# A change to a kernel

A Trainium2 kernel in raw Bass. Each change is traced through the code before it is run; then its result is given, and at the end why.

## The inputs

From the reference program:

~~~python
D_MODEL = 1024
BATCH = 1
SEQ = 512
DEPTH = 2
DEC_BATCH = 1
DEC_SEQ = 32
PAST_LEN = 256
CHUNK = 64
Q_BLOCK = 128
EPS = 1e-6
H_A = 8
A_NOPE = 64
A_ROPE = 32
A_V = 64
Q_LORA = 384
KV_LORA = 256
ROPE_THETA = 10000.0
H_B = 8
D_B = 64
H_C = 8
D_C = 64
H_IDX = 8
D_IDX = 64
TOPK_MAX = 256
NUM_BUCKETS = 32
MAX_DISTANCE = 256
N_BRANCH = 3
MIX_W = 512
D_FF = 2816
IN_SPLITS = (Q_LORA, KV_LORA, A_ROPE,
             H_B * D_B, H_B * D_B, H_B * D_B,
             H_C * D_C, D_C, D_C, H_IDX * D_IDX, D_IDX, H_IDX,
             D_MODEL, D_MODEL, D_MODEL)
IN_OFFSETS = tuple(int(o) for o in np.cumsum(IN_SPLITS)[:-1])
N_IN = int(sum(IN_SPLITS))
kernel_name = 'hybrid_mla_stickbreak_dsa_stream'
_drawn_inputs = setup_inputs
def setup_inputs(seed: int = 0) -> dict:
    key = jax.random.key(seed)
    ks = jax.random.split(key, 24)
    def nrm(k, shape, scale):
        return jax.random.normal(k, shape, jnp.float32) * scale
    def gain(k, shape):
        return 1.0 + 0.02 * jax.random.normal(k, shape, jnp.float32)
    return {
        'x_prompt': nrm(ks[0], (BATCH, SEQ, D_MODEL), 1.0),
        'x_sample': nrm(ks[1], (DEC_BATCH, DEC_SEQ, D_MODEL), 1.0),
        'cache_mla_ckv': nrm(ks[2], (DEPTH, DEC_BATCH, PAST_LEN, KV_LORA), 1.0),
        'cache_mla_krope': nrm(ks[3], (DEPTH, DEC_BATCH, PAST_LEN, A_ROPE), 1.0),
        'cache_sb_k': nrm(ks[4], (DEPTH, DEC_BATCH, PAST_LEN, H_B, D_B), 1.0),
        'cache_sb_v': nrm(ks[5], (DEPTH, DEC_BATCH, PAST_LEN, H_B, D_B), 1.0),
        'cache_dsa_k': nrm(ks[6], (DEPTH, DEC_BATCH, PAST_LEN, D_C), 1.0),
        'cache_dsa_v': nrm(ks[7], (DEPTH, DEC_BATCH, PAST_LEN, D_C), 1.0),
        'cache_dsa_kidx': nrm(ks[8], (DEPTH, DEC_BATCH, PAST_LEN, D_IDX), 1.0),
        'rel_bias': nrm(ks[9], (NUM_BUCKETS, H_C), 0.3),
        'ffn_pre_gain': gain(ks[10], (DEPTH, 2, D_MODEL)),
        'w_ffn_up': nrm(ks[11], (DEPTH, 2, D_MODEL, 2 * D_FF), D_MODEL ** -0.5),
        'w_ffn_down': nrm(ks[12], (DEPTH, 2, D_FF, D_MODEL), D_FF ** -0.5),
        'ffn_post_gain': gain(ks[13], (DEPTH, 2, D_MODEL)),
        'mix_pre_gain': gain(ks[14], (DEPTH, D_MODEL)),
        'w_in': nrm(ks[15], (DEPTH, D_MODEL, N_IN), D_MODEL ** -0.5),
        'mla_q_norm': gain(ks[16], (DEPTH, Q_LORA)),
        'w_mla_uq': nrm(ks[17], (DEPTH, Q_LORA, H_A * (A_NOPE + A_ROPE)), Q_LORA ** -0.5),
        'mla_kv_norm': gain(ks[18], (DEPTH, KV_LORA)),
        'w_mla_ukv': nrm(ks[19], (DEPTH, KV_LORA, H_A * (A_NOPE + A_V)), KV_LORA ** -0.5),
        'w_branch': nrm(ks[20], (DEPTH, N_BRANCH, MIX_W, D_MODEL), MIX_W ** -0.5),
        'w_o': nrm(ks[21], (DEPTH, D_MODEL, D_MODEL), D_MODEL ** -0.5),
        'mix_post_gain': gain(ks[22], (DEPTH, D_MODEL)),
    }
def setup_inputs(seed=0):
    import zlib
    import numpy as np
    out = dict(_drawn_inputs(seed))
    spreads = {}
    factors = {'mla_q_norm': 6.367, 'mla_kv_norm': 2.973}
    for name, (base, spread) in spreads.items():
        noise = np.random.default_rng([zlib.crc32(name.encode()), seed]).standard_normal(out[name].shape)
        drawn = base * np.exp(spread * noise) if base else spread * noise
        out[name] = __import__('jax').numpy.asarray(drawn.astype(out[name].dtype))
    for name, factor in factors.items():
        out[name] = (out[name] * factor).astype(out[name].dtype)
    return out
~~~

## The kernel

This version passes the check below. Parts that the changes do not touch are left out, as marked.

~~~python
import math
from contextlib import ExitStack
import numpy as np
import concourse.bass as bass
from concourse import mybir
F32 = mybir.dt.float32
F32R = mybir.dt.float32r
BF16 = mybir.dt.bfloat16
ALU = mybir.AluOpType
ACT = mybir.ActivationFunctionType
AX_X = mybir.AxisListType.X
P = 128
DEPTH, D, D_FF = 2, 1024, 2816
SEQ, NEW, PAST = 512, 32, 256
TOK = SEQ + NEW
HALF = TOK // 2
NKEY = SEQ + PAST + NEW
KEY_NEW = SEQ + PAST
CHUNK, QB = 64, 128
NBLK = SEQ // QB
H, DH, ROPE = 8, 64, 32
Q_LORA, KV_LORA = 384, 256
MIX = H * DH
KD, KF = D // P, D_FF // P
# ... lines 25 to 30 left out
SCALE_A = (64 + 32) ** -0.5
SCALE_C = DH ** -0.5
SCALE_I = DH ** -0.5 * H ** -0.5
NREL = 640
W_S = PAST + NEW
SLOT = 2048
NSLOT = 4
# ... lines 38 to 50 left out
T_A, T_M, T_B = 0, T_FFN, T_FFN + T_MIX
NORMS = {"pre_a": (0, 0, 8), "post_a": (1, 8, 8), "mix": (2, 16, 8), "q": (3, 24, 3), "kv": (4, 27, 2),
# ... lines 53 to 60 stand in the diff
N_BU = N_BP + 3
MASK_AT = [0, 128, 384, 768, 1280]
MASK_W = [128, 256, 384, 512, W_S]
ACC_AT = {1: 1024, 2: 1280, 4: 1664, 3: 2176}
def mixer_tiles():
    t = ["kI"] + [f"qI{i}" for i in range(4)] + ["kC", "vw", "v0", "v1"]
    t += [f"qC{i}" for i in range(4)] + ["kr", "krs"] + [f"ql{i}" for i in range(KQ)] + [f"kv{i}" for i in range(KKV)]
# ... lines 68 to 73 left out
FILLS = [[(0, 16), (16, 32), (32, 48), (48, 60), (60, 72)]] * 6 + [[(0, 24), (24, 48), (48, 60), (60, 72)]] * 2
FILL = [(n, a, b) for n, spans in enumerate(FILLS) for a, b in spans]
# ... lines 76 to 78 left out
MIX_CHUNKS = ([("w_in", i, 2048, TILES[2 * i + 1]) for i in range(3)]
# ... lines 80 to 85 left out
IN_PIECES = ([(i // 2, (i % 2) * 1024, 1024) for i in range(6)]
# ... lines 87 to 91 left out
def build(nc, d):
    with ExitStack() as ctx:
        def sb(name, shape, dt=F32):
            return ctx.enter_context(nc.sbuf_tensor(name, shape, dt))
        def sem(name):
            return ctx.enter_context(nc.semaphore(name))
        PS = ctx.enter_context(nc.psum_tensor("PS", [P, 8, 512], F32))
# ... lines 99 to 103 left out
        ring = sb("ring", [P, NSLOT, SLOT])
        ring_r = nc.alloc_sbuf_tensor_at("ring_r", [P, NSLOT, SLOT], F32R, offset=ring_at)
        cst = sb("cst", [P, 6, P])
        ropes = sb("ropes", [P, 2, TOK])
        gain = sb("gain", [P, DEPTH, N_SQ])
        sq = sb("sq", [P, 2, TOK])
        rstd = sb("rstd", [P, TOK])
# ... lines 111 to 121 stand in the diff
        def region_r(name, at, *shape):
            return nc.alloc_sbuf_tensor_at(name, [P, *shape], F32R, offset=arena_at + 4 * at)
        def region(at, *shape):
            n = int(np.prod(shape))
            v = arena[:, at:at + n]
            if len(shape) == 2:
                v = v.rearrange("p (a b) -> p a b", a=shape[0])
            return v
# ... lines 130 to 140 left out
        kC = region(4032, NKEY)
        qC = region(4832, 4, TOK)
        qB = region(7008, 4, TOK)
        kB = region(9184, 4, NKEY)
        kr = region(12384, NKEY)
        msk = arena[:, 13536:13536 + 784].bitcast(BF16)
# ... lines 147 to 157 left out
        vw_f = region(22296, SEQ + P)
        kr_raw = region(22296, 2, TOK)
        sb_s = region(17552, 2, 1664)
        sb_a = region(20880, 2, 1280)
        sb_s3 = region(28952, 2, 512)
        sb_e = [sq[:, :, 0:512], region(27928, 2, 512)]
        VA = region(0, 7, 512)
# ... lines 165 to 173 stand in the diff
        onehot = region(NREL, NREL)
        relb = region(2 * NREL, H)
        ident_b, sb_mask_b, chunk_mask_b = (
            nc.alloc_sbuf_tensor_at(name, [P, P], BF16, offset=arena_at + 4 * at)
            for name, at in (("ident_b", 13184), ("sb_mask_b", 13312), ("chunk_mask_b", 27800)))
        o_l = [region_r(f"o_l{b}", at, 4, TOK) for b, at in enumerate((21272, 7008, 4832))]
# ... lines 180 to 182 left out
        y_m = region(4832, KD, TOK)
        gate_t, mt = sq[:, 1, :], rstd[:]
        merged = xT
        S = {n: sem(n) for n in (
            "consts_in", "x_in", "gain_in", "table_out", "table_in", "xnew", "hready", "sq_ready", "sq_used",
# ... lines 188 to 194 stand in the diff
        vacated = [sem("tile_vacated0"), sem("tile_vacated1")]
        loaded = [sem(f"slot_loaded{i}") for i in range(NSLOT)]
        blk = ctx.enter_context(nc.Block())
        def alone(eng):
            eng.nop(nofuse=True)
# ... lines 200 to 215 left out
            return sb_a[:, :, at:at + P * (i + 1)] if u < N_BP else sb_a[:, :, P * (u - N_BP):P * (u - N_BP) + P]
        def turn_of(name):
# ... lines 218 to 240 stand in the diff
            sp.dma_start(xT[:], d["x"]).then_inc(S["x_in"], 16)
            sp.dma_start(cst[:], d["cst"]).then_inc(S["consts_in"], 16)
            sp.dma_start(gain[:], d["gains"]).then_inc(S["gain_in"], 16)
            def load(src, n, ch):
                slot = ch % NSLOT
                sp.dma_start(ring[:, slot, 0:n], src).then_inc(loaded[slot], 16)
# ... lines 247 to 275 left out
            def mixer(l):
                sp.wait_ge(S["xnew"], l * 24 + 16)
                sp.dma_start(d["xs"], xT[:]).then_inc(S["x_saved"], 16)
                for k in range(CH_MIX):
# ... lines 280 to 289 left out
                    if k + NSLOT < CH_MIX:
                        name, i, n, _ = MIX_CHUNKS[k + NSLOT]
# ... lines 292 to 305 left out
        def _(pool):
# ... lines 307 to 311 left out
                return bass.AP(d["t5"].tensor, h * P * NREL + c0 + P - 1, [[NREL - 1, rows], [1, n]])
# ... lines 313 to 324 left out
            for l in range(DEPTH):
# ... lines 326 to 343 left out
                def row(name, src, out="rows_out"):
                    dst = d[name][bass.ds(l, 1)]
                    dst = dst.rearrange("l p a b -> p (l a) b" if len(src.shape) == 3 else "l p a b -> p (l a b)")
# ... lines 347 to 386 left out
                pool.wait_ge(S["sb_out"], l * 5 + 5)
# ... lines 388 to 393 left out
                for h in range(4):
                    pool.dma_start(T5[:, h, :], toeplitz(h, P, 0, 512)).then_inc(S[t5_sem(h)], 16)
                for h in range(H):
                    j, g = h % 4, h // 4
                    pool.dma_start(T5s[32 * j:32 * j + 32, g, :], toeplitz(h, NEW, 128, W_S)).then_inc(S["t5s_in"], 16)
# ... lines 399 to 402 left out
                pool.wait_ge(S["branch_out"], l * N_PAIR + 5 + 2)
                split(0, qAn, 2)
                for m in range(KD, 2 * KD):
                    if m > KD:
                        gate_low(m)
# ... lines 408 to 414 stand in the diff
                for m in range(2 * KD, N_MERGE):
                    gate_low(m)
                    branch_low(m)
                for n, (ch, at, m) in enumerate(OUT_PIECES):
# ... lines 419 to 423 left out
        def _(pe):
            mm = nc.tensor.matmul
            pe.sem_inc(vacated[0], 2)
# ... lines 427 to 435 stand in the diff
            pe.sem_inc(S["sb_pv"], 1)
            pe.wait_ge(S["table_in"], 32)
            for c in range(2):
                last = mm(PS[0:H, c, 0:320], relb[0:32, :], onehot[0:32, 320 * c:320 * c + 320], start=True, stop=True)
# ... lines 440 to 455 left out
            def square_sum(l, norm, k):
                j, q0, K = NORMS[norm]
                if k == 0 and norm != "kv":
                    pe.wait_ge(S["root"], l * N_NORM + j + 1)
                pe.wait_ge(S["sq_ready"], l * N_SQ + q0 + k + 1)
                if norm == "kv" and k == 0:
                    pe.wait_ge(S["idx_rel"], l * 32 + 34)
# ... lines 463 to 466 left out
            def sum_partitions(l, norm):
                j, q0, K = NORMS[norm]
# ... lines 469 to 476 left out
            def split_product(l, u, piece, hs, w_l, x_h, x_l, first=True, last=True, buf=piece_m):
                K = len(x_h)
# ... lines 479 to 699 left out
            def branch_b(l):
                nb, npv = l * N_BU, l * (N_BP + 1)
                rows = (NEW, P, P)
                def scores(u):
                    bank = pair_bank(u)
                    pe.wait_ge(S["sb_a_ready"], nb + u + 1)
                    if u < N_BP:
                        hp, j = u // 4, 3 - u % 4
                        w = SEQ - P * j
                        for e in range(2):
                            mm(PS[:, bank + e, 0:w], kB[64 * e:64 * e + 64, hp, P * j:P * j + P], qB[64 * e:64 * e + 64, hp, P * j:SEQ],
                               start=True, stop=False, skip_group_check=True)
                        if u == 0:
                            pe.wait_ge(S["masks_ready"], l * 3 + 3)
                        for e in range(2):
                            ins = mm(PS[:, bank + e, 0:P], ident_b[:], sb_mask_b[:], start=False, stop=True, skip_group_check=True)
                    else:
                        kt = 2 - (u - N_BP)
                        m, k0 = rows[u - N_BP], SEQ + P * kt
                        for h in range(H):
                            r = 64 * (h % 2)
                            ins = mm(PS[0:m, bank + h % 2, 32 * (h // 2):32 * (h // 2) + 32], kB[r:r + 64, h // 2, k0:k0 + m],
                                     qB[r:r + 64, h // 2, SEQ:TOK], start=h < 2, stop=kt != 2, skip_group_check=True)
                        if kt == 2:
                            for e in range(2):
                                for j in range(4):
                                    ins = mm(PS[0:m, bank + e, 32 * j:32 * j + 32], ident[0:NEW, 0:NEW], sb_mask[0:NEW, 0:NEW],
                                             start=False, stop=True, skip_group_check=True)
                    ins.then_inc(S["sb_done"], 1)
                def cumulate(u):
                    bank = pair_bank(u)
# ... lines 731 to 740 left out
                    else:
                        m = rows[u - N_BP]
                        alone(pe)
                        for e in range(2):
                            for v in range(N_BP, u):
                                m2 = rows[v - N_BP]
                                mm(PS[0:m, bank + e, 0:P], neg_ones[0:m2, 0:m], soft_plus(v)[0:m2, e, :], start=False, stop=False,
                                   skip_group_check=True)
                            ins = mm(PS[0:m, bank + e, 0:P], neg_tri[0:m, 0:m], soft_plus(u)[0:m, e, :], start=False, stop=True,
                                     skip_group_check=True)
                    ins.then_inc(S["sb_cum"], 1)
                def values(u):
                    hp, i = u // 4, u % 4
                    j = 3 - i
                    pe.wait_ge(S["sb_a_ready"], nb + u + 4)
                    if i == 0 and hp >= 2:
                        pe.wait_ge(S["sb_out"], l * 5 + hp - 1)
                    for e in range(2):
                        h = 2 * hp + e
                        ins = mm(PS[64 * e:64 * e + 64, 4 + hp % 2, P * j:SEQ], VB[:, j, DH * h:DH * h + DH], stick_weights(u)[:, e, :],
                                 start=i == 0, stop=i == 3, skip_group_check=True)
                    ins.then_inc(S["sb_pv"], 1)
# ... lines 763 to 772 left out
                pe.wait_ge(S["sb_out"], l * 5 + 3)
                alone(pe)
            def sample_values(l):
                rows = (NEW, P, P)
                for hp in range(N_HP):
                    for u in (N_BU - 1, N_BU - 2, N_BU - 3):
                        m, kt = rows[u - N_BP], 2 - (u - N_BP)
                        for e in range(2):
                            h, r = 2 * hp + e, 64 * e
                            ins = mm(PS[r:r + 64, 4, 32 * hp:32 * hp + 32], VB[0:m, 4 + kt, DH * h:DH * h + DH],
                                     stick_weights(u)[0:m, e, 32 * hp:32 * hp + 32],
                                     start=u == N_BU - 1, stop=u == N_BP, skip_group_check=True)
# ... lines 785 to 822 stand in the diff
                            else:
# ... lines 824 to 882 stand in the diff
                        pe.wait_ge(S["br_out"], l * N_MERGE + m + 1)
# ... lines 884 to 889 stand in the diff
                ffn(l, T_B, CH_B, PC_B, "pre_b", "post_b", 16)
        N_ACT = 70
        @blk.scalar
        def _(act):
            A = nc.scalar.activation
# ... lines 895 to 897 left out
            A(topw_tab[0:H, :].rearrange("p (a b) -> p a b", a=2), PS[0:H, 0:2, 0:320], ACT.Copy).then_inc(S["tab_sb"], 1)
            act.wait_ge(S["init_ready"], 1)
            def square(l, norm, k, src, scale=1.0):
                act.wait_ge(S["sq_used"], l * N_SQ + NORMS[norm][1] + k + 1)
                b = (k + (norm == "kv")) % 2
                A(sq[:, b, :] if len(src.shape) == 2 else sq[:, b, :].rearrange("p (a b) -> p a b", a=2),
                  src, ACT.Square, scale=scale).then_inc(S["sq_ready"], 1)
            def root(l, norm, dst=rstd[:], bank=4):
                j, q0, K = NORMS[norm]
                act.wait_ge(S["sq_used"], l * N_SQ + q0 + K + 2)
                A(dst.rearrange("p (a b) -> p a b", a=2), PS[:, bank:bank + 2, 0:HALF], ACT.Sqrt, scale=1.0 / (K * P),
                  bias=eps_c[:]).then_inc(S["root"], 1)
# ... lines 910 to 1086 left out
            def gate(l, m):
                act.wait_ge(S["gate_done"], l * N_MERGE + m + 1)
                act.wait_ge(S["br_out"], l * N_MERGE + m + 1)
                u = 3 if m < 2 * KD else 0
                A(gate_t.rearrange("p (a b) -> p a b", a=2), unit(u)[:, :, 0:HALF], ACT.Tanh, scale=0.5).then_inc(S["gate_out"], 1)
                if m + 1 < N_MERGE:
                    high(CH_M + 21 + m, 0, 0, 0, 1024, l)
                else:
                    high(CH_M + OUT_PIECES[0][0], 0, 0, OUT_PIECES[0][1], OUT_PIECES[0][2], l)
            def branch(l, m):
                act.wait_ge(S["br_done"], l * N_MERGE + m + 1)
                if m + 1 < N_MERGE:
                    high(CH_M + 21 + m, 0, 1, 1024, 512, l)
                else:
                    high(CH_M + OUT_PIECES[1][0], 0, 1, OUT_PIECES[1][1], OUT_PIECES[1][2], l)
            def branch_b(l):
# ... lines 1103 to 1108 left out
                def soft(u):
# ... lines 1110 to 1114 left out
                    A(e, PS[0:m, pair_bank(u):pair_bank(u) + 2, 0:w], ACT.Abs).then_inc(S["act_step"], 1)
                    act.wait_ge(S["act_step"], st + 2 * u + 1)
                    A(e, e, ACT.Exp, scale=-1.0).then_inc(S["act_step"], 1)
                    act.wait_ge(S["act_step"], st + 2 * u + 2)
                    A(e, e, ACT.Ln, bias=1.0).then_inc(S["sb_soft"], 1)
                def weights(u):
# ... lines 1121 to 1124 left out
                    A(stick_weights(u)[0:m], PS[0:m, pair_bank(u):pair_bank(u) + 2, 0:w], ACT.Exp).then_inc(S["sb_a_ready"], 1)
                def out_pair(p):
                    act.wait_ge(S["sb_pv"], npv + 4 * p + 5)
                    A(qB[:, p, 0:SEQ], PS[:, 4 + p % 2, :], ACT.Copy).then_inc(S["sb_out"], 1)
                for v in range(N_BU + 2):
                    if v >= 2:
                        weights(v - 2)
                    if v < N_BU:
                        soft(v)
# ... lines 1134 to 1184 stand in the diff
                mixer(l)
                ffn(l, T_B, CH_B, "pre_b", "post_b", 2)
        N_DVE = [None]
        @blk.vector
        def _(dve):
# ... lines 1190 to 1192 left out
            dve.sem_inc(S["xnew"], 8)
# ... lines 1194 to 1197 left out
            def link(l, ins):
                count[0] += 1
                ins.then_inc(S["dve_step"], 1)
                dve.wait_ge(S["dve_step"], l * per + count[0])
                alone(dve)
            def invert(l, norm, r=rstd[:]):
                j = NORMS[norm][0]
                dve.wait_ge(S["root"], l * N_NORM + j + 2)
                V.reciprocal(r, r).then_inc(S["inv"], 1)
# ... lines 1207 to 1223 left out
            def post_norm(l, norm, y, half, n_y, then=None):
                c0 = NORMS[norm][1]
                for k in range(KD - 1):
# ... lines 1227 to 1229 left out
                    ins = V.tensor_tensor(rstd[:], rstd[:], sq[:, k % 2, :], ALU.add) if k else V.tensor_copy(rstd[:], sq[:, 0, :])
                    ins.then_inc(S["sq_used"], 1)
                invert(l, norm)
                def scale(k):
                    V.scalar_tensor_tensor(out=y[:, k, :], in0=y[:, k, :], scalar=g_of(l, c0 + k), in1=rstd[:],
                                           op0=ALU.mult, op1=ALU.mult).then_inc(S["yscaled"], 1)
                def add(k):
# ... lines 1237 to 1294 left out
                            V.tensor_scalar(a, rel[:, i % 2, 0:w], wI[:, s, h:h + 1], None, ALU.mult).then_inc(S["idx_acc"], 1)
# ... lines 1296 to 1343 left out
            def merge(l, m):
                halves = lambda v: v.rearrange("p (a b) -> p a b", a=2)
                ph, n = m // KD, m % KD
                if m == 0:
                    dve.wait_ge(S["x_saved"], 16 * (l + 1))
                dve.wait_ge(S["gate_out"], l * N_MERGE + m + 2)
                dve.wait_ge(S["br_done"], l * N_MERGE + m + 1)
                V.scalar_tensor_tensor(out=halves(merged[:, n, :] if ph == 0 else mt), in0=halves(gate_t), scalar=1.0,
                                       in1=unit(3 if ph < 2 else 1)[:, :, 0:HALF], op0=ALU.add, op1=ALU.mult).then_inc(S["br_out"], 1)
                if ph == 0:
                    return
                dve.wait_ge(S["br_out"], l * N_MERGE + m + 2)
                if ph == 1:
                    V.tensor_tensor(merged[:, n, :], merged[:, n, :], mt, ALU.add).then_inc(S["merge_step"], 1)
                    dve.wait_ge(S["merge_step"], l * 3 * KD + n + 1)
                    return
                V.tensor_tensor(merged_h[:, n, :], merged[:, n, :], mt, ALU.add).then_inc(S["merge_step"], 1)
                V.tensor_tensor(mt, merged[:, n, :], mt, ALU.add).then_inc(S["merge_step"], 1)
                dve.wait_ge(S["merge_step"], l * 3 * KD + KD + 2 * n + 2)
                V.tensor_tensor(merged_l[:, n, :], mt, merged_h[:, n, :].bitcast(F32), ALU.subtract).then_inc(S["merge_ready"], 1)
                dve.wait_ge(S["merge_ready"], l * KD + n + 1)
            def select_round(l, s, r):
                w, k = MASK_W[s], (TOPK if s < 4 else TOPK_S)
                src = acc[:, ACC_AT[s]:ACC_AT[s] + w] if r == 0 else topw[:, 0:w]
# ... lines 1368 to 1388 left out
            def rotate_keys(l):
# ... lines 1390 to 1393 left out
                V.tensor_tensor(rope_t, kr_raw[:, 0, :], ropes[:, 0, :], ALU.mult).then_inc(S["rope_step"], 1)
                dve.wait_ge(S["rope_step"], l * 3 + 1)
                for a, b, c in ((0, SEQ, 0), (KEY_NEW, NKEY, SEQ)):
                    V.tensor_tensor(kr[:, a:b], rope_t[:, c:c + b - a], kr_raw[:, 1, c:c + b - a], ALU.add).then_inc(S["rope_step"], 1)
                dve.wait_ge(S["rope_step"], l * 3 + 3)
            def branch_b(l):
# ... lines 1400 to 1404 left out
                for u in range(N_BU):
# ... lines 1406 to 1409 left out
                    V.scalar_tensor_tensor(out=soft_plus(u)[0:m], in0=PS[0:m, pair_bank(u):pair_bank(u) + 2, 0:w], scalar=0.0,
                                           in1=sb_e[u % 2][0:m, :, 0:w], op0=ALU.max, op1=ALU.add).then_inc(S["sb_sp_ready"], 1)
                    if u < N_BP and u % 4 in (1, 2):
# ... lines 1413 to 1417 left out
                        V.tensor_tensor(later_keys(u % 4 + 1), soft_plus(u), before, ALU.add).then_inc(S["sb_later"], 1)
                    if u < N_BP:
# ... lines 1420 to 1472 stand in the diff
                count[0] = 0
                ffn(l, T_A, "pre_a", "post_a", 0, None)
                mixer(l)
# ... lines 1476 to 1482 stand in the diff
    n = np.abs(rel)
# ... lines 1484 to 1504 left out
def kernel(**inputs):
# ... lines 1506 to 1508 left out
    L = DEPTH
    onehot, cst, ropes = shape_constants()
    at = np.concatenate([[0], np.cumsum([384, 256, 32, 512, 512, 512, 512, 64, 64, 512, 64, 8, 1024, 1024, 1024])])
# ... lines 1512 to 1515 left out
    cols = np.concatenate([part["ki"], part["ki"], part["qi"], part["kc"], part["kc"], part["qc"],
# ... lines 1517 to 1519 left out
    def tiles(w, n):
# ... lines 1521 to 1568 left out
    outs = {"y": (P, KD, TOK), "o_kr": (L, ROPE, TOK),
# ... lines 1570 to 1576 stand in the diff
    dram["xs"] = nc.dram_tensor("x_spill", (P, KD, TOK), F32, kind="Internal").ap()
    dram["t5"] = nc.dram_tensor("t5_by_distance", (H, P, NREL), F32, kind="Internal").ap()
    build(nc, dram)
    r = {k: _run_out for k, _run_out in _run(nc, [arrays], core_ids=[0]).results[0].items()}
    o = {k: r[f"out_{k}"] for k in outs}
# ... lines 1582 to 1592 left out
~~~

## The check

Each version is built for the chip and then run in the instruction-level simulator with its race detector on. The run must end, and the outputs must be finite and agree with the reference within bounds. A version can fail by a data race, a semaphore race, a deadlock, NaN or inf, wrong values, a read of memory that it has not written, or a refusal by the build. The simulator fills memory that was never written with NaN and refuses most reads of bytes that still belong to an earlier tile.

## Change 1, to the kernel above

~~~diff
--- before.py
+++ after.py
@@ -53,8 +53,8 @@
          "mix_post": (5, 29, 8), "pre_b": (6, 37, 8), "post_b": (7, 45, 8)}
 N_NORM, N_SQ = 8, 53
 LAG = 5
-UNITS = [(p, s, e) for p in range(4) for s in range(NBLK) for e in range(2)] + [(4, 4, 0), (4, 4, 1)]
-N_UNIT = 2 * len(UNITS)
+STEPS = [(p, s) for p in range(4) for s in range(NBLK)] + [(4, 4)]
+N_STEP = len(STEPS)
 N_PAIR = 10
 N_HP = 4
 N_BP = N_HP * NBLK
@@ -111,11 +111,11 @@
         eps_c = sb("eps_c", [P, 1])
         m8 = sb("m8", [P, 8])
         cnt = sb("cnt", [P, 4])
-        mx = sb("mx", [P, 2])
-        nbias = sb("nbias", [P, 2])
-        sums = sb("sums", [P, 2, 8])
-        rinv = sb("rinv", [P, 2, 8])
-        ARENA = 32328
+        mx = sb("mx", [P, 2, 2])
+        nbias = sb("nbias", [P, 2, 2])
+        sums = sb("sums", [P, 2, 2])
+        rinv = sb("rinv", [P, 2, 4])
+        ARENA = 34376
         arena_at = nc.sbuf_base
         arena = sb("arena", [P, ARENA])
         ones, neg_ones, neg_tri, ident, sb_mask, chunk_mask = (cst[:, i, :] for i in range(6))
@@ -165,9 +165,8 @@
         kA = region(9184, 4, NKEY)
         qAr = region(20184, 2, TOK)
         qAn = region(21272, 4, TOK)
-        prob = region(14320, 2, 512)
-        probT = region(15344, 2, 512)
-        OT = region(16368, 2, 512)
+        probs = [region(14320, 2, 512), region(30280, 2, 512)]
+        probT = [region(15344, 2, 512), region(16368, 2, 512)]
         T5 = region(17552, 4, 512)
         T5s = region(19600, 2, W_S)
         topw_tab = region(28288, NREL)
@@ -188,7 +187,7 @@
             "root", "inv", "yscaled", "cache_in", "rows_out", "y_out", "idx_done", "idx_rel", "idx_acc",
             "sel_ready", "lat_ready", "rope_step", "qr_ready", "dve_step", "act_step", "sb_done", "sb_soft",
             "sb_sp_ready", "sb_cum", "sb_later", "sb_a_ready", "sb_pv", "sb_out", "s_done", "bias_ready", "probs_ready",
-            "pt_done", "pt_copied", "pv_done", "heads_normed", "ot_done", "branch_out", "t5_in01", "t5_in2", "t5_in3", "t5s_in",
+            "pt_done", "pt_copied", "pv_done", "rinv_ready", "norm_ready", "branch_out", "t5_in01", "t5_in2", "t5_in3", "t5s_in",
             "merge_ready", "merge_step", "gate_done", "gate_out", "br_done", "br_out", "x_saved", "x_back", "init_ready", "tab_ps", "tab_sb", "u_norm", "u_high",
             "w_high", "w_low", "half_read", "gate_step", "v_step", "split", "split_c", "vw_turned", "rows_ki", "silu_done", "ropes_in", "masks_ready")}
         done = [sem("tile_done0"), sem("tile_done1")]
@@ -218,23 +217,21 @@
             return T_M + TILE[name] // 2
         def keys(s):
             return (SEQ, W_S) if s == 4 else (0, QB * (s + 1))
-        def score_bank(c, i):
-            return (len(UNITS) * c + i) % 2
-        def probs(c, i):
-            j = (len(UNITS) * c + i) % 3
-            return prob[:, j, :] if j < 2 else sq[:, 0, 0:512]
+        def step_of(l, c, q):
+            return (2 * l + c) * N_STEP + q
         def key_tiles(s):
             k0, w = keys(s)
             return [(k0 + 128 * t, min(128, w - 128 * t), 128 * t, (4 + t) if s == 4 else t)
                     for t in range((w + 127) // 128)]
-        def copy_probs(eng, copy, n0, i):
-            eng.wait_ge(S["pt_done"], n0 + i + 4)
-            eng.wait_ge(S["pv_done"], n0 + i + 1)
-            tiles = key_tiles(UNITS[i][1])
-            full = [t for t in tiles if t[1] == P]
-            ins = copy(probT[:, i % 2, 0:P * len(full)], PS[:, 2 + i % 2, 0:P * len(full)])
-            for _, m, at, _ in tiles[len(full):]:
-                ins = copy(probT[0:m, i % 2, at:at + P], PS[0:m, 2 + i % 2, at:at + P])
+        def copy_probs(eng, copy, l, c, q):
+            n, b = step_of(l, c, q), step_of(l, c, q) % 2
+            eng.wait_ge(S["pt_done"], n + 3)
+            eng.wait_ge(S["pv_done"], n + 1)
+            tiles = key_tiles(STEPS[q][1])
+            full = P * sum(t[1] == P for t in tiles)
+            ins = copy(probT[b][:, :, 0:full], PS[:, 2:4, 0:full])
+            for _, m, at, _ in tiles[full // P:]:
+                ins = copy(probT[b][0:m, :, at:at + P], PS[0:m, 2:4, at:at + P])
             ins.then_inc(S["pt_copied"], 1)
         @blk.sync
         def _(sp):
@@ -408,7 +405,7 @@
                     branch_low(m)
                     if m - KD in (1, 3):
                         h0 = 4 + (m - KD - 1)
-                        pool.wait_ge(S["bias_ready"], l * N_UNIT + 34 + 8 * ((h0 - 4) // 2 + 1))
+                        pool.wait_ge(S["bias_ready"], step_of(l, 1, 4 * ((h0 - 4) // 2) + 3) + 1)
                         alone(pool)
                         for h in (h0, h0 + 1):
                             pool.dma_start(T5[:, h % 4, :], toeplitz(h, P, 0, 512)).then_inc(S[t5_sem(h)], 16)
@@ -427,9 +424,8 @@
             pe.sem_inc(vacated[1], 2)
             pe.sem_inc(S["sq_used"], 2)
             pe.sem_inc(S["root"], 1)
-            for n in ("idx_rel", "idx_acc", "probs_ready", "pt_done", "pt_copied", "pv_done", "heads_normed",
-                      "ot_done", "branch_out"):
-                pe.sem_inc(S[n], 3 if n in ("probs_ready", "pt_done") else 2)
+            for n in ("idx_rel", "idx_acc", "probs_ready", "pt_done", "pt_copied", "pv_done", "branch_out"):
+                pe.sem_inc(S[n], 2)
             pe.sem_inc(S["gate_out"], 1)
             pe.sem_inc(S["br_out"], 1)
             pe.sem_inc(S["sb_a_ready"], 3)
@@ -785,38 +781,38 @@
                 ins.then_inc(S["sb_pv"], 1)
             def attend(l, c):
                 V = (VA, VC)[c]
-                n0, q0 = l * N_UNIT + c * 34, l * N_PAIR + 5 * c
-                def scores(i):
-                    p, s, _ = UNITS[i]
+                def scores(q):
+                    p, s = STEPS[q]
                     k0, w = keys(s)
-                    pe.wait_ge(S["probs_ready"], n0 + i + 3)
+                    if c == 0 or q == 0:
+                        pe.wait_ge(S["probs_ready"], step_of(l, c, q) + 2)
+                    else:
+                        pe.wait_ge(S["bias_ready"], step_of(l, c, q))
                     if s < 4:
                         qs = slice(P * s, P * s + P)
-                        outs = [PS[:, score_bank(c, i + e), 0:w] for e in range(2)]
                         if c == 1:
                             for e in range(2):
-                                mm(outs[e], qC[64 * e:64 * e + 64, p, qs], kC[64 * e:64 * e + 64, 0:w], start=True,
-                                   stop=True).then_inc(S["s_done"], 1)
-                            return
-                        for e in range(2):
-                            r = 64 * e
-                            mm(outs[e], qAn[r:r + 64, p, qs], kA[r:r + 64, p, 0:w], start=True, stop=False, skip_group_check=True)
-                        for e in range(2):
-                            h = 2 * p + e
-                            r4 = 32 * (h % 4)
-                            mm(outs[e], qAr[r4:r4 + 32, h // 4, qs], kr[r4:r4 + 32, 0:w], start=False, stop=False,
-                               skip_group_check=True)
-                        for e in range(2):
-                            mm(outs[e][:, w - P:w], ident_b[:], chunk_mask_b[:], start=False, stop=True,
-                               skip_group_check=True).then_inc(S["s_done"], 1)
+                                ins = mm(PS[:, e, 0:w], qC[64 * e:64 * e + 64, p, qs], kC[64 * e:64 * e + 64, 0:w], start=True, stop=True)
+                        else:
+                            for e in range(2):
+                                r = 64 * e
+                                mm(PS[:, e, 0:w], qAn[r:r + 64, p, qs], kA[r:r + 64, p, 0:w], start=True, stop=False,
+                                   skip_group_check=True)
+                            for e in range(2):
+                                h = 2 * p + e
+                                r4 = 32 * (h % 4)
+                                mm(PS[:, e, 0:w], qAr[r4:r4 + 32, h // 4, qs], kr[r4:r4 + 32, 0:w], start=False, stop=False,
+                                   skip_group_check=True)
+                            for e in range(2):
+                                ins = mm(PS[:, e, w - P:w], ident_b[:], chunk_mask_b[:], start=False, stop=True, skip_group_check=True)
+                        ins.then_inc(S["s_done"], 1)
                         return
                     alone(pe)
                     for e in range(2):
-                        bank = score_bank(c, i + e)
                         for j in range(4):
                             h = 4 * e + j
                             r = 64 * (h % 2)
-                            out = PS[32 * j:32 * j + 32, bank, 0:w]
+                            out = PS[32 * j:32 * j + 32, e, 0:w]
                             if c == 0:
                                 mm(out, qAn[r:r + 64, h // 2, SEQ:TOK], kA[r:r + 64, h // 2, k0:k0 + w], start=True, stop=False,
                                    skip_group_check=True)
@@ -824,59 +820,42 @@
                                 ins = mm(out, qC[r:r + 64, h // 2, SEQ:TOK], kC[r:r + 64, k0:k0 + w], start=True, stop=True)
                         if c == 0:
                             for j in range(4):
-                                out = PS[32 * j:32 * j + 32, bank, 0:w]
+                                out = PS[32 * j:32 * j + 32, e, 0:w]
                                 ins = mm(out, qAr[32 * j:32 * j + 32, e, SEQ:TOK], kr[32 * j:32 * j + 32, k0:k0 + w], start=False,
                                          stop=True, skip_group_check=True)
-                        ins.then_inc(S["s_done"], 1)
-                def transposes(i):
-                    pe.wait_ge(S["probs_ready"], n0 + i + 4)
-                    pe.wait_ge(S["pt_copied"], n0 + i + 1)
+                    ins.then_inc(S["s_done"], 1)
+                def transposes(q):
+                    n = step_of(l, c, q)
+                    pe.wait_ge(S["norm_ready"], n + 1)
+                    pe.wait_ge(S["pt_copied"], n + 2)
                     alone(pe)
-                    for _, m, at, _ in key_tiles(UNITS[i][1]):
-                        ins = nc.tensor.transpose(PS[0:m, 2 + i % 2, at:at + P], probs(c, i)[:, at:at + m], ident)
+                    for e in range(2):
+                        for _, m, at, _ in key_tiles(STEPS[q][1]):
+                            ins = nc.tensor.transpose(PS[0:m, 2 + e, at:at + P], probs[n % 2][:, e, at:at + m], ident)
                     ins.then_inc(S["pt_done"], 1)
-                def values(i):
-                    p, s, e = UNITS[i]
-                    pe.wait_ge(S["pt_copied"], n0 + i + 3)
-                    if (s, e) in ((0, 0), (4, 0)):
-                        pe.wait_ge(S["heads_normed"], q0 + p + 2)
+                def values(q):
+                    p, s = STEPS[q]
+                    n, g = step_of(l, c, q), 5 * (2 * l + c) + p
+                    pe.wait_ge(S["pt_copied"], n + 3)
+                    if s in (0, 4):
+                        pe.wait_ge(S["branch_out"], g + 1)
                     if s == 4:
                         alone(pe)
-                    bank = 4
                     tiles = key_tiles(s)
-                    for j in range(1 if s < 4 else 4):
-                        h = 2 * p + e if s < 4 else 4 * e + j
-                        out = PS[:, bank, P * s + DH * e:P * s + DH * e + DH] if s < 4 else PS[32 * j:32 * j + 32, bank, DH * e:DH * e + DH]
-                        hv = DH * h if c == 0 else 0
-                        for n, (_, m, at, vt) in enumerate(tiles):
-                            pt = probT[0:m, i % 2, at:at + P] if s < 4 else probT[0:m, i % 2, at + 32 * j:at + 32 * j + 32]
-                            ins = mm(out, pt, V[0:m, vt, hv:hv + DH], start=n == 0, stop=n == len(tiles) - 1)
+                    for hp in range(1 if s < 4 else 4):
+                        for t, (_, m, at, vt) in enumerate(tiles):
+                            for e in range(2):
+                                h = 2 * p + e if s < 4 else 2 * hp + e
+                                hv = DH * h if c == 0 else 0
+                                if s < 4:
+                                    cols, pt = slice(P * s, P * s + P), probT[n % 2][0:m, e, at:at + P]
+                                else:
+                                    i = at + NEW * (h % 4)
+                                    cols, pt = slice(NEW * hp, NEW * hp + NEW), probT[n % 2][0:m, h // 4, i:i + NEW]
+                                ins = mm(PS[DH * e:DH * e + DH, 4 + g % 2, cols], V[0:m, vt, hv:hv + DH], pt,
+                                         start=t == 0, stop=t == len(tiles) - 1, skip_group_check=True)
                     ins.then_inc(S["pv_done"], 1)
-                def turn_pair(p):
-                    q = 5 * c + p
-                    pe.wait_ge(S["heads_normed"], q0 + p + 3)
-                    pe.wait_ge(S["branch_out"], q0 + p + 2)
-                    alone(pe)
-                    if p < 4:
-                        for s in range(NBLK):
-                            ins = nc.tensor.transpose(PS[:, 5, P * s:P * s + P], OT[:, q % 2, P * s:P * s + P], ident)
-                    else:
-                        for e in range(2):
-                            ins = nc.tensor.transpose(PS[0:DH, 5, P * e:P * e + P], OT[:, q % 2, DH * e:DH * e + DH], ident)
-                    ins.then_inc(S["ot_done"], 1)
-                n = len(UNITS)
-                ends = {7: 0, 15: 1, 23: 2, 31: 3, 33: 4}
-                if c == 0:
-                    pe.wait_ge(S["sb_out"], l * 5 + 5)
-                for i in range(n + 4):
-                    if i < n and i % 2 == 0:
-                        scores(i)
-                    if 2 <= i <= n + 1:
-                        transposes(i - 2)
-                    if 3 <= i <= n + 2:
-                        values(i - 3)
-                    if i - 4 in ends:
-                        turn_pair(ends[i - 4])
+                def dense(i):
                     fill, a, b = FILL[i]
                     m = KD * c + fill
                     if a == 0:
@@ -884,6 +863,17 @@
                     if a == 48:
                         pe.wait_ge(S["gate_out"], l * N_MERGE + m + 2)
                     merge_span(l, m, 3, a, b)
+                if c == 0:
+                    pe.wait_ge(S["sb_out"], l * 5 + 5)
+                for i in range(N_STEP + 2):
+                    if i < N_STEP:
+                        scores(i)
+                    dense(2 * i)
+                    if 1 <= i <= N_STEP:
+                        transposes(i - 1)
+                    dense(2 * i + 1)
+                    if i >= 2:
+                        values(i - 2)
             for l in range(DEPTH):
                 ffn(l, T_A, CH_A, PC_A, "pre_a", "post_a", 0)
                 mixer(l)
@@ -1134,51 +1124,49 @@
                     if v >= 7 and v % 4 == 3:
                         out_pair((v - 7) // 4)
             def attend(l, c):
-                n0, q0 = l * N_UNIT + c * 34, l * N_PAIR + 5 * c
                 dst = (qAn, qC)[c]
-                def softmax(i):
-                    p, s, e = UNITS[i]
-                    w = keys(s)[1]
-                    q = 5 * c + p
-                    act.wait_ge(S["bias_ready"], n0 + i + 1)
-                    if (s, e) in ((0, 0), (4, 0)):
-                        act.wait_ge(S["heads_normed"], q0 + p + 1)
+                def softmax(q):
+                    n, b, w = step_of(l, c, q), step_of(l, c, q) % 2, keys(STEPS[q][1])[1]
+                    act.wait_ge(S["bias_ready"], n + 1)
                     if c == 0:
-                        act.wait_ge(S["pt_done"], n0 + i + 1)
-                        src = PS[:, score_bank(c, i), 0:w]
+                        act.wait_ge(S["pt_done"], n + 1)
+                    for e in range(2):
+                        ins = A(probs[b][:, e, 0:w], PS[:, e, 0:w] if c == 0 else probs[b][:, e, 0:w], ACT.Exp,
+                                scale=SCALE_A if c == 0 else 1.0, bias=nbias[:, b, e:e + 1], accum_out=sums[:, b, e:e + 1])
+                    ins.then_inc(S["probs_ready"], 1)
+                def normalise(q):
+                    n, b, w = step_of(l, c, q), step_of(l, c, q) % 2, keys(STEPS[q][1])[1]
+                    act.wait_ge(S["rinv_ready"], n + 1)
+                    act.wait_ge(S["probs_ready"], n + 3)
+                    for e in range(2):
+                        ins = A(probs[b][:, e, 0:w], probs[b][:, e, 0:w], ACT.Copy, scale=rinv[:, b, e:e + 1])
+                    ins.then_inc(S["norm_ready"], 1)
+                def out_pair(p):
+                    g = 5 * (2 * l + c) + p
+                    act.wait_ge(S["pv_done"], step_of(l, c, min(4 * p + 3, N_STEP - 1)) + 3)
+                    if p < 4:
+                        A(dst[:, p, 0:SEQ], PS[:, 4 + g % 2, :], ACT.Copy).then_inc(S["branch_out"], 1)
                     else:
-                        src = probs(c, i)[:, 0:w]
-                    col = 2 * s + e if s < 4 else e
-                    A(probs(c, i)[:, 0:w], src, ACT.Exp, scale=SCALE_A if c == 0 else 1.0, bias=nbias[:, i % 2:i % 2 + 1],
-                      accum_out=sums[:, q % 2, col:col + 1]).then_inc(S["probs_ready"], 1)
-                def copy_t(i):
-                    copy_probs(act, lambda o, x: A(o, x, ACT.Copy), n0, i)
-                def out_pair(p):
-                    q = 5 * c + p
-                    act.wait_ge(S["ot_done"], q0 + p + 3)
-                    if p < 4:
-                        A(dst[:, p, 0:SEQ], PS[:, 5, :], ACT.Copy).then_inc(S["branch_out"], 1)
-                        return
-                    for e in range(2):
-                        ins = A(dst[DH * e:DH * e + DH, :, SEQ:TOK],
-                                PS[0:DH, 5, 0:2 * P].rearrange("p (a e b) -> p e a b", a=4, e=2)[:, e], ACT.Copy)
-                    ins.then_inc(S["branch_out"], 1)
-                n = len(UNITS)
-                ends = {7: 0, 15: 1, 23: 2, 31: 3, 33: 4}
-                for i in range(n + 4):
-                    if i:
-                        fill, a, b = FILL[i - 1]
-                        if b == 48:
-                            gate(l, KD * c + fill)
-                        if b == 72:
-                            branch(l, KD * c + fill)
-                    if i < n:
+                        A(dst[:, :, SEQ:TOK], PS[:, 4 + g % 2, 0:P].rearrange("p (a b) -> p a b", a=4),
+                          ACT.Copy).then_inc(S["branch_out"], 1)
+                def dense(i):
+                    fill, _, b = FILL[i]
+                    if b == 48:
+                        gate(l, KD * c + fill)
+                    if b == 72:
+                        branch(l, KD * c + fill)
+                for i in range(N_STEP + 2):
+                    if i < N_STEP:
                         softmax(i)
-                    if c == 1 and 2 <= i <= n + 1:
-                        copy_t(i - 2)
-                    if i - 4 in ends:
-                        out_pair(ends[i - 4])
-                branch(l, KD * c + KD - 1)
+                    dense(2 * i)
+                    if i < N_STEP:
+                        normalise(i)
+                    if c == 1 and 1 <= i <= N_STEP:
+                        copy_probs(act, lambda o, x: A(o, x, ACT.Copy), l, c, i - 1)
+                    dense(2 * i + 1)
+                    if i >= 5 and i % 4 == 1:
+                        out_pair((i - 5) // 4)
+                out_pair(4)
             act.wait_ge(S["x_in"], 16)
             for l in range(DEPTH):
                 ffn(l, T_A, CH_A, "pre_a", "post_a", 0)
@@ -1420,53 +1408,43 @@
                         select_round(l, 3, u)
                 dve.wait_ge(S["sb_out"], l * 5 + 5)
             def attend(l, c):
-                n0, q0 = l * N_UNIT + c * 34, l * N_PAIR + 5 * c
-                def bias(i):
-                    p, s, e = UNITS[i]
-                    w = keys(s)[1]
-                    x = PS[:, score_bank(c, i), 0:w]
-                    dve.wait_ge(S["s_done"], n0 + i + 1)
-                    dve.wait_ge(S["probs_ready"], n0 + i + 2)
+                def bias(q):
+                    p, s = STEPS[q]
+                    n, b, w = step_of(l, c, q), step_of(l, c, q) % 2, keys(s)[1]
+                    x = PS[:, 0:2, 0:w]
+                    dve.wait_ge(S["s_done"], n + 1)
+                    dve.wait_ge(S["probs_ready"], n + 1)
                     if c == 1:
-                        h = 2 * p + e
                         if s == 0:
-                            if h < 4:
+                            if p < 2:
                                 dve.wait_ge(S["t5_in01"], (l * 4 + 4) * 16)
                             else:
-                                dve.wait_ge(S[f"t5_in{h // 2}"], (l * 2 + 2) * 16)
-                        if s == 4 and e == 0:
+                                dve.wait_ge(S[f"t5_in{p}"], (l * 2 + 2) * 16)
+                        if s == 4:
                             dve.wait_ge(S["t5s_in"], (l * 8 + 8) * 16)
-                        t5 = T5[:, h % 4, 384 - P * s:384 - P * s + w] if s < 4 else T5s[:, e, :]
-                        dve.wait_ge(S["pt_done"], n0 + i + 1)
-                        x = probs(c, i)[:, 0:w]
-                        link(l, V.scalar_tensor_tensor(out=x, in0=PS[:, score_bank(c, i), 0:w], scalar=SCALE_C, in1=t5, op0=ALU.mult,
-                                                       op1=ALU.add))
-                        link(l, V.tensor_tensor(x, x, msk[:, MASK_AT[s]:MASK_AT[s] + w], ALU.add))
-                    link(l, V.tensor_reduce(mx[:, i % 2:i % 2 + 1], x, AX_X, ALU.max))
-                    V.tensor_scalar(nbias[:, i % 2:i % 2 + 1], mx[:, i % 2:i % 2 + 1], -SCALE_A if c == 0 else -1.0, None,
-                                    ALU.mult).then_inc(S["bias_ready"], 1)
-                def normalise(p, i):
-                    q = 5 * c + p
-                    n = 8 if p < 4 else 2
-                    dve.wait_ge(S["pv_done"], n0 + i + 3)
-                    dve.wait_ge(S["probs_ready"], n0 + i + 4)
-                    dve.wait_ge(S["ot_done"], q0 + p + 1)
-                    link(l, V.reciprocal(rinv[:, q % 2, 0:n], sums[:, q % 2, 0:n]))
-                    V.tensor_tensor(OT[:, q % 2, 0:n * DH].rearrange("p (a b) -> p a b", a=n),
-                                    PS[:, 4, 0:n * DH].rearrange("p (a b) -> p a b", a=n),
-                                    rinv[:, q % 2, 0:n].unsqueeze(2).broadcast_to([P, n, DH]), ALU.mult).then_inc(S["heads_normed"], 1)
-                n = len(UNITS)
-                ends = {7: 0, 15: 1, 23: 2, 31: 3, 33: 4}
-                for i in range(n + 4):
-                    if i and FILL[i - 1][2] == 72:
-                        merge(l, KD * c + FILL[i - 1][0])
-                    if i < n:
+                        h = 2 * p % 4
+                        t5 = T5[:, h:h + 2, 384 - P * s:384 - P * s + w] if s < 4 else T5s
+                        dve.wait_ge(S["pt_done"], n + 1)
+                        x = probs[b][:, :, 0:w]
+                        link(l, V.scalar_tensor_tensor(out=x, in0=PS[:, 0:2, 0:w], scalar=SCALE_C, in1=t5, op0=ALU.mult, op1=ALU.add))
+                        link(l, V.tensor_tensor(x, x, msk[:, MASK_AT[s]:MASK_AT[s] + w].unsqueeze(1).broadcast_to([P, 2, w]), ALU.add))
+                    link(l, V.tensor_reduce(mx[:, b, :], x, AX_X, ALU.max))
+                    V.tensor_scalar(nbias[:, b, :], mx[:, b, :], -SCALE_A if c == 0 else -1.0, None, ALU.mult).then_inc(S["bias_ready"], 1)
+                def inverse(q):
+                    n, b = step_of(l, c, q), step_of(l, c, q) % 2
+                    dve.wait_ge(S["probs_ready"], n + 3)
+                    V.reciprocal(rinv[:, b, 0:2], sums[:, b, :]).then_inc(S["rinv_ready"], 1)
+                def dense(i):
+                    if FILL[i][2] == 72:
+                        merge(l, KD * c + FILL[i][0])
+                for i in range(N_STEP + 2):
+                    if i < N_STEP:
                         bias(i)
-                    if c == 0 and 2 <= i <= n + 1:
-                        copy_probs(dve, V.tensor_copy, n0, i - 2)
-                    if i - 3 in ends:
-                        normalise(ends[i - 3], i - 3)
-                merge(l, KD * c + KD - 1)
+                        inverse(i)
+                    dense(2 * i)
+                    if c == 0 and 1 <= i <= N_STEP:
+                        copy_probs(dve, V.tensor_copy, l, c, i - 1)
+                    dense(2 * i + 1)
             for k in range(KD):
                 split_input(0, "pre_a", 0, k)
             for l in range(DEPTH):
@@ -1476,7 +1454,7 @@
                 ffn(l, T_B, "pre_b", "post_b", 2, (lambda k: split_input(l + 1, "pre_a", 0, k)) if l + 1 < DEPTH else None)
                 assert count[0] == per, count[0]
 DVE_STEPS = (1 + 1 + 2 + sum(2 * (k // 8) - 1 + 7 for k in (TOPK, TOPK, TOPK, TOPK_S)) + 1
-             + len(UNITS) * (1 + 3) + N_PAIR)
+             + N_STEP * (1 + 3))
 def t5_buckets():
     rel = np.arange(NREL) - (SEQ - 1)
     nb, max_exact = 16, 8
@@ -1570,7 +1548,7 @@
             "p_ki": (L, DH, 1, SEQ), "s_ki": (L, DH, 1, NEW), "p_kc": (L, DH, 1, SEQ), "s_kc": (L, DH, 1, NEW),
             "p_vb": (L, P, 4, 512), "s_vb": (L, NEW, 1, 512), "p_vc": (L, P, 4, DH), "s_vc": (L, NEW, 1, DH),
             "p_kb": (L, P, 4, SEQ), "s_kb": (L, P, 4, NEW), "p_ckv": (L, P, 2, SEQ), "s_ckv": (L, P, 2, NEW)}
-    nc = _bacc.Bacc("TRN2", target_bir_lowering=False, num_devices=1)
+    nc = _bacc.Bacc("TRN2", target_bir_lowering=False, num_devices=1, dynamic_dma_scratch_size=8192)
     arrays = {f"in_{k}": np.ascontiguousarray(v) for k, v in arrays.items()}
     dram = {k[3:]: nc.dram_tensor(k, v.shape, F32, kind="ExternalInput").ap() for k, v in arrays.items()}
     dram |= {k: nc.dram_tensor(f"out_{k}", v, F32, kind="ExternalOutput").ap() for k, v in outs.items()}
~~~

### Trace

1. Hunks in order.
 - `UNITS`/`N_UNIT` (34 units) become `STEPS`/`N_STEP` (17 steps of two heads).
 - `mx`, `nbias`, `sums`, `rinv` get parity shapes; `ARENA` goes from 32328 to 34376.
 - `probs` is at 14320 and 30280, `probT` at 15344 and 16368; `OT` is gone.
 - `rinv_ready`, `norm_ready` replace `heads_normed`, `ot_done`.
 - `copy_probs` copies banks 2 and 3 at once.
 - The Pool wait for T5 reload is renumbered; the loop's initial increments are all 2.
 - PE `attend`: scores in banks 0,1, transposes in 2,3, values transposed into `4 + g % 2`; `turn_pair` goes.
 - ACT `attend` gains `normalise`; DVE gains `inverse`, loses `normalise`.
 - `DVE_STEPS` is renumbered; `dynamic_dma_scratch_size=8192`.

2. Counts. STEPS has 4·4+1 = 17 entries. The loops run i = 0..18 and call `dense(2 * i)` and `dense(2 * i + 1)`, so 38 pieces. FILL has 6·5+2·4 = 38. `link` runs once per step at c=0 and three times at c=1: 17·(1+3), as `N_STEP * (1 + 3)` says. The old `N_PAIR` term belonged to the deleted reciprocal link. The assertion on `count[0]` holds.

3. Are banks 0,1 reused too early? At c=0, `scores(q)` waits `probs_ready` ≥ n+2; with 2 preset, that is n softmaxes, so step n-1 has read the banks. At c=1 q>0 it waits `bias_ready` ≥ n, and bias n-1 moved the scores to SBUF before incrementing. At c=1 q=0 (n=17) it needs 19, meaning all c=0 softmaxes. ACT reads after `bias_ready` n+1, so it does not meet DVE in the bank.

4. Banks 2,3 and `probT`. Transposes of n wait `norm_ready` n+1 (this step) and `pt_copied` n+2 (n copies, step n-1 out). The copy waits `pt_done` n+3 (this step) and `pv_done` n+1 (step n-2 consumed the same parity). Values wait `pt_copied` n+3. For q=16, tiles are 128, 128, 32: full=256, then `[0:32, 2:4, 256:384]`, and values read only 32 rows there. No unwritten row is read.

5. `probs`, `nbias`, `sums`, `rinv`. Softmax n at c=0 waits `pt_done` n+1, so n-2 is transposed; at c=1 DVE waits that before writing `probs[b]`. `nbias[b]` is rewritten after `probs_ready` n+1, step n-2. `sums[b]`: ACT itself waited `rinv_ready` for n-2 in `normalise`. `rinv[b]`: `inverse(n)` follows softmax n, which follows the transposes of n-2, which waited on that normalise. `normalise` also waits its own `probs_ready` n+3 before editing in place, so the same-engine read after write is covered.

6. Does one initial count matter, since `probs_ready` and `pt_done` fell from 3 to 2? Each wait above was evaluated with 2: first trip n=0 meets thresholds 2, 1, 1, 2, 1 at once, and 3 only after real work. Closed.

7. Output banks. Pair g writes bank 4+g%2. `values` at s=0 or 4 waits `branch_out` ≥ g+1, i.e. g-1 pairs copied, so pair g-2 has left the bank. For g=5 (c=1, p=0) the need is 6, pairs 0..3. `out_pair(p)` waits `pv_done` for step 4p+3, value n+3. ACT calls it at i=5, 9, 13, 17 and after the loop for p=4. PE issues `values(3)` at i=5, so it is reachable. The Pool wait at `l * N_PAIR + 5 + 2` still means five pairs.

8. Layout. `mm(out, lhsT, rhs)` gives V.T @ probT: 64 rows by 128 queries, at partitions 64e, which is `dst[:, p, 0:SEQ]`. For samples, score rows are 32j for h=4e+j; values read `h // 4` and `NEW * (h % 4)`, and write columns 32hp; the copy views 128 columns as 4 by 32. Correct.

9. Does `start` of one head wipe the other? The e groups interleave in one bank. The Trainium skill's PSUM page says a first matmul clears bits over the bank by the quadrants written; e=0 takes quadrants 0–1, e=1 takes 2–3, so they are independent. A later s or hp clears bits only of finished groups, and data stays.

10. Deadlock. Take i=5. PE: scores 5, dense 10, transposes 4, dense 11, values 3. ACT: softmax 5, dense 10, normalise 5, copy 4 (c=1), dense 11, out_pair 0. DVE: bias 5, inverse 5, dense 10, copy 4 (c=0), dense 11. A gate at an even piece follows softmax i, which needs only scores i. A gate at an odd piece follows normalise i and copy i-1, whose transposes precede that piece on PE. A merge at 2i follows `inverse(i)`, fed by softmax before ACT's dense. PE's next piece then waits on engines that can advance. At i=17, 18, transposes 16, copy 16 and values 16 drain.

11. T5 reload: h0=4 waits step 3 of c=1, h0=6 step 7, the last readers of slots 0,1 and 2,3; the bias count comes after its links. Pool stops before `gate_low(KD+2)`, needed at dense 12, long after bias 3. No cycle.

12. Operands. DVE reads one PSUM tensor, `[P,2,w]`; the mask broadcast is an SBUF source. `T5[:, h:h+2, ...]` with h = 2p%4 is 0 or 2; T5s is indexed by h//4 = e. ACT Copy with a `[P,1]` scale: the ScalarE page lists per-partition scale, and nothing printed refuses it.

13. Space. Arena grows 8192 bytes; `mx` and `nbias` add 16, `sums` loses 48, `rinv` 32: net 8128. The SBUF page gives 16 KiB as descriptor scratch; setting 8192 frees 8192, so growth is covered by 64 bytes. Whether Pool's descriptors fit the smaller scratch is undecidable from the printed lines, though the toeplitz copies are 128 row runs each.

14. Is 30280..31304 free? `sb_s3` ends at 29976, and `chunk_mask_b` at 27864. The old arena's last 2048 words began at 30280, and ARENA grows by exactly 2048, which fits a tail buffer placed relative to ARENA. The defining lines are left out. `probT[1]`, 16368..17392, takes OT's place and ends below T5 at 17552.

15. Every traced reuse is closed by a wait. The riskiest new access is `probs[1]` at 30280, whose neighbours are partly unseen; its reuse is closed by `act.wait_ge(S["pt_done"], n + 1)` and its c=1 twin. No fault follows from the printed lines, so a pass is forecast, with an overlap race or a refusal as the remainder.

Verdict before the run: it passes the check (chance of passing: 80 in 100).

### Result

The version passed the check. It also gave the right result on a Trainium2 chip.

## Why change 1 passed

A near version was refused by the build:

~~~text
AssertionError: SBUF tensor act_h_51 offset=90512 not aligned to 32
  line 1557, in kernel: build(nc, dram)
  line 130, in build: act_h = region_r("act_h", 0, KF, TOK)
  line 123, in region_r: return nc.alloc_sbuf_tensor_at(name, [P, *shape], F32R, offset=arena_at + 4 * at)
~~~

From that version to this one:

~~~diff
--- before.py
+++ after.py
@@ -115,5 +115,5 @@
         nbias = sb("nbias", [P, 2, 2])
         sums = sb("sums", [P, 2, 2])
-        rinv = sb("rinv", [P, 2, 2])
+        rinv = sb("rinv", [P, 2, 4])
         ARENA = 34376
         arena_at = nc.sbuf_base
@@ -1434,5 +1434,5 @@
                     n, b = step_of(l, c, q), step_of(l, c, q) % 2
                     dve.wait_ge(S["probs_ready"], n + 3)
-                    V.reciprocal(rinv[:, b, :], sums[:, b, :]).then_inc(S["rinv_ready"], 1)
+                    V.reciprocal(rinv[:, b, 0:2], sums[:, b, :]).then_inc(S["rinv_ready"], 1)
                 def dense(i):
                     if FILL[i][2] == 72:
~~~

The place that could most easily break is the base of the arena. `arena_at = nc.sbuf_base` is taken right after the small buffers, and `act_h = region_r("act_h", 0, KF, TOK)` is placed at exactly that address. The near version's message states the rule: "offset=90512 not aligned to 32". 90512 is 32·2828 + 16. The SBUF page gives only element alignment for operands, so the 32-byte rule for a tensor placed at a fixed offset rests on the builder's message.

In the near version `mx`, `nbias`, `sums` and `rinv` take 16 bytes per partition each, 64 in all, against 8 + 8 + 64 + 64 = 144 before: 80 less, which is not a multiple of 32. `rinv = sb("rinv", [P, 2, 4])` adds 16 bytes. The four then take 80, the change is 64, and the base is likely 90528 = 32·2829 (this offset is not printed). `rinv[:, b, 0:2]` keeps the reciprocal's output the same shape as `sums[:, b, :]`; the two added columns per parity are padding that no printed line reads. The halved `dynamic_dma_scratch_size` pays for the arena's 8192 bytes, and 8192 is itself a multiple of 32.

The new pipeline holds through its waits, for example `act.wait_ge(S["pt_done"], n + 1)` before `probs[b]` is overwritten at c=0.

The trace in hindsight. The forecast was right. Steps 3 to 7 and 10 decided it: their preset counts, buffer parities and program orders recount correctly. Step 13's sum is right too (8192 + 16 − 48 − 32 = 8128, 64 spare), but it asks only whether the bytes fit, so it misses the base alignment, where the near version failed.

One statement is false, in step 13: "the toeplitz copies are 128 row runs each". `toeplitz(h, P, 0, 512)` has 128 rows, but `toeplitz(h, NEW, 128, W_S)` has 32. Two more are too narrow: step 1's "17 steps of two heads" misses that the last step, `(4, 4)`, holds all eight heads, and step 10's "needs only scores i" leaves out that softmax i also waits `bias_ready` and, at c=0, `pt_done` for step i-2, whose transposes PE issues earlier, so its conclusion stands.

Step 14 guessed at a tail buffer whose lines are left out, and step 13 left the scratch open. The pass settles, for this kernel in the simulator and on the chip, that 8192 bytes of scratch suffice and that no harmful overlap arises at 30280.

To carry over. When a change resizes small SBUF buffers allocated before a base that is read back and used for placement at a fixed offset, add up the bytes by which that base moves and check the result against the builder's 32-byte alignment, as well as checking that the space suffices.
